# Issue timing of the memory-attention stages in the second layer's input projection, and the engine used for the deferred layer-norm mean subtraction

A Trainium2 kernel in Tile, reviewed for correctness before it was run.

## The reference

~~~python
import math
import jax, jax.numpy as jnp
from jax import lax
import numpy as np
D_MODEL = 2048
BATCH = 1
SEQ = 256
DEPTH = 2
DEC_BATCH = 1
DEC_SEQ = 64
PAST_LEN = 512
CHUNK = 64
N_A_LAYERS = DEPTH // 2
N_B_LAYERS = DEPTH - N_A_LAYERS
HEAD_DIM = 128
D_MIX = D_MODEL
D_MEM = D_MIX // 4
N_MEM_HEADS = D_MEM // HEAD_DIM
D_MAIN = D_MIX - D_MEM
N_SB_HEADS = D_MAIN // HEAD_DIM
CONV_W = 3
N_MEM = 256
D_FF = 4 * D_MODEL
Q_BLOCK = 128
K_BLOCK = 128
ALPHA = (2.0 * DEPTH) ** 0.25
BETA = (8.0 * DEPTH) ** -0.25
LN_EPS = 1e-5
kernel_name = 'yoco_shortconv_stickbreak_step'
def layer_norm(x, g, b):
    xf = x.astype(jnp.float32)
    mu = jnp.mean(xf, axis=-1, keepdims=True)
    var = jnp.mean(jnp.square(xf - mu), axis=-1, keepdims=True)
    y = (xf - mu) * lax.rsqrt(var + LN_EPS) * g.astype(jnp.float32) + b.astype(jnp.float32)
    return y.astype(x.dtype)
def short_conv(u, w, prev):
    T = u.shape[1]
    up = jnp.concatenate([prev, u], axis=1)
    y = up[:, 0:T] * w[:, 0]
    for j in range(1, CONV_W):
        y = y + up[:, j:j + T] * w[:, j]
    return y, up[:, -(CONV_W - 1):]
def mem_attend(q, mk, mv):
    s = jnp.einsum('bthd,bmhd->bhtm', q, mk).astype(jnp.float32) / math.sqrt(HEAD_DIM)
    p = jax.nn.softmax(s, axis=-1).astype(mv.dtype)
    return jnp.einsum('bhtm,bmhd->bthd', p, mv)
def stick_breaking(q, k, v, q_start):
    B, Tq, H, Dh = q.shape
    Tk = k.shape[1]
    qb = Q_BLOCK if Tq % Q_BLOCK == 0 else Tq
    nq = Tq // qb
    nk = -(-Tk // K_BLOCK)
    pad = nk * K_BLOCK - Tk
    k = jnp.pad(k, ((0, 0), (0, pad), (0, 0), (0, 0)))
    v = jnp.pad(v, ((0, 0), (0, pad), (0, 0), (0, 0)))
    kb = k.reshape(B, nk, K_BLOCK, H, Dh).transpose(1, 0, 2, 3, 4)
    vb = v.reshape(B, nk, K_BLOCK, H, Dh).transpose(1, 0, 2, 3, 4)
    k_pos = jnp.arange(nk * K_BLOCK, dtype=jnp.int32).reshape(nk, K_BLOCK)
    qs = q.reshape(B, nq, qb, H, Dh).transpose(1, 0, 2, 3, 4)
    q_pos = (q_start + jnp.arange(Tq, dtype=jnp.int32)).reshape(nq, qb)
    scale = 1.0 / math.sqrt(Dh)
    def q_block(args):
        qi, qp = args
        def k_step(carry, kargs):
            acc, out = carry
            ki, vi, kp = kargs
            z = jnp.einsum('bqhd,bkhd->bhqk', qi, ki).astype(jnp.float32) * scale
            valid = kp[None, :] < qp[:, None]
            u = jnp.where(valid, jax.nn.log_sigmoid(-z), 0.0)
            suffix = lax.cumsum(u, axis=3, reverse=True) - u
            log_a = jax.nn.log_sigmoid(z) + suffix + acc[..., None]
            a = jnp.where(valid, jnp.exp(log_a), 0.0)
            out = out + jnp.einsum('bhqk,bkhd->bhqd', a, vi.astype(jnp.float32))
            return (acc + jnp.sum(u, axis=-1), out), None
        init = (jnp.zeros((B, H, qb), jnp.float32), jnp.zeros((B, H, qb, Dh), jnp.float32))
        (_, out), _ = lax.scan(k_step, init, (kb, vb, k_pos), reverse=True)
        return out.transpose(0, 2, 1, 3)
    o = lax.map(q_block, (qs, q_pos))
    return o.transpose(1, 0, 2, 3, 4).reshape(B, Tq, H, Dh).astype(q.dtype)
def mem_kv_from_tokens(mem, w_mem_kv):
    kv = jnp.einsum('bmd,lde->lbme', mem, w_mem_kv)
    B = mem.shape[0]
    mk = kv[..., :D_MEM].reshape(DEPTH, B, N_MEM, N_MEM_HEADS, HEAD_DIM)
    mv = kv[..., D_MEM:].reshape(DEPTH, B, N_MEM, N_MEM_HEADS, HEAD_DIM)
    return mk, mv
def trunk(x, conv_prev, k_past, v_past, mem_k, mem_v, q_start,
          w_in_a, conv_w, w_in_b, w_kv, w_out, w_ff1, w_ff2, ln_g, ln_b):
    B, T, _ = x.shape
    conv_states = []
    k_new = None
    v_new = None
    k_all = None
    v_all = None
    for layer in range(DEPTH):
        if layer < N_A_LAYERS:
            h = x @ w_in_a[layer]
            xin = h[..., :D_MAIN]
            gate_b = h[..., D_MAIN:2 * D_MAIN]
            gate_c = h[..., 2 * D_MAIN:3 * D_MAIN]
            q_m = h[..., 3 * D_MAIN:]
            cu, st = short_conv(gate_c * xin, conv_w[layer], conv_prev[layer])
            conv_states.append(st)
            main = gate_b * cu
        else:
            if k_new is None:
                kv = x @ w_kv
                k_new = kv[..., :D_MAIN].reshape(B, T, N_SB_HEADS, HEAD_DIM)
                v_new = kv[..., D_MAIN:].reshape(B, T, N_SB_HEADS, HEAD_DIM)
                if k_past is None:
                    k_all, v_all = k_new, v_new
                else:
                    k_all = jnp.concatenate([k_past, k_new], axis=1)
                    v_all = jnp.concatenate([v_past, v_new], axis=1)
            h = x @ w_in_b[layer - N_A_LAYERS]
            q_sb = h[..., :D_MAIN].reshape(B, T, N_SB_HEADS, HEAD_DIM)
            q_m = h[..., D_MAIN:]
            main = stick_breaking(q_sb, k_all, v_all, q_start).reshape(B, T, D_MAIN)
        mo = mem_attend(q_m.reshape(B, T, N_MEM_HEADS, HEAD_DIM), mem_k[layer], mem_v[layer])
        mix = jnp.concatenate([main, mo.reshape(B, T, D_MEM)], axis=-1) @ w_out[layer]
        x = layer_norm(ALPHA * x + mix, ln_g[layer, 0], ln_b[layer, 0])
        f = jnp.square(jax.nn.relu(x @ w_ff1[layer])) @ w_ff2[layer]
        x = layer_norm(ALPHA * x + f, ln_g[layer, 1], ln_b[layer, 1])
    return x, jnp.stack(conv_states), k_new, v_new
def setup_inputs(seed: int = 0) -> dict:
    key = jax.random.key(seed)
    ks = jax.random.split(key, 24)
    def nrm(k, shape, s=1.0):
        return jax.random.normal(k, shape, jnp.float32) * s
    d_in_a = 3 * D_MAIN + D_MEM
    d_in_b = D_MAIN + D_MEM
    return {
        'x_prompt': nrm(ks[0], (BATCH, SEQ, D_MODEL)),
        'x_sample': nrm(ks[1], (DEC_BATCH, DEC_SEQ, D_MODEL)),
        'state_conv': nrm(ks[2], (N_A_LAYERS, DEC_BATCH, CONV_W - 1, D_MAIN)),
        'cache_k': nrm(ks[3], (DEC_BATCH, PAST_LEN, N_SB_HEADS, HEAD_DIM)),
        'cache_v': nrm(ks[4], (DEC_BATCH, PAST_LEN, N_SB_HEADS, HEAD_DIM)),
        'cache_mem_k': nrm(ks[5], (DEPTH, DEC_BATCH, N_MEM, N_MEM_HEADS, HEAD_DIM)),
        'cache_mem_v': nrm(ks[6], (DEPTH, DEC_BATCH, N_MEM, N_MEM_HEADS, HEAD_DIM)),
        'mem_prompt': nrm(ks[7], (BATCH, N_MEM, D_MODEL)),
        'w_in_a': nrm(ks[8], (N_A_LAYERS, D_MODEL, d_in_a), D_MODEL ** -0.5),
        'conv_w': nrm(ks[9], (N_A_LAYERS, D_MAIN, CONV_W), CONV_W ** -0.5),
        'w_in_b': nrm(ks[10], (N_B_LAYERS, D_MODEL, d_in_b), D_MODEL ** -0.5),
        'w_kv': jnp.concatenate([nrm(ks[11], (D_MODEL, D_MAIN), D_MODEL ** -0.5),
                                 nrm(ks[12], (D_MODEL, D_MAIN), D_MODEL ** -0.5 * BETA)], axis=-1),
        'w_mem_kv': jnp.concatenate([nrm(ks[13], (DEPTH, D_MODEL, D_MEM), D_MODEL ** -0.5),
                                     nrm(ks[14], (DEPTH, D_MODEL, D_MEM), D_MODEL ** -0.5 * BETA)], axis=-1),
        'w_out': nrm(ks[15], (DEPTH, D_MIX, D_MODEL), D_MIX ** -0.5 * BETA),
        'w_ff1': nrm(ks[16], (DEPTH, D_MODEL, D_FF), D_MODEL ** -0.5),
        'w_ff2': nrm(ks[17], (DEPTH, D_FF, D_MODEL), D_FF ** -0.5 * BETA),
        'ln_g': 1.0 + nrm(ks[18], (DEPTH, 2, D_MODEL), 0.01),
        'ln_b': nrm(ks[19], (DEPTH, 2, D_MODEL), 0.01),
    }
def reference(x_prompt, x_sample, state_conv, cache_k, cache_v, cache_mem_k, cache_mem_v,
              mem_prompt, w_in_a, conv_w, w_in_b, w_kv, w_mem_kv, w_out, w_ff1, w_ff2,
              ln_g, ln_b):
    mem_k_p, mem_v_p = mem_kv_from_tokens(mem_prompt, w_mem_kv)
    conv_zero = jnp.zeros((N_A_LAYERS, x_prompt.shape[0], CONV_W - 1, D_MAIN), x_prompt.dtype)
    y_prompt, conv_p, k_p, v_p = trunk(
        x_prompt, conv_zero, None, None, mem_k_p, mem_v_p, 0,
        w_in_a, conv_w, w_in_b, w_kv, w_out, w_ff1, w_ff2, ln_g, ln_b)
    y_sample, conv_s, k_s, v_s = trunk(
        x_sample, state_conv, cache_k, cache_v, cache_mem_k, cache_mem_v, cache_k.shape[1],
        w_in_a, conv_w, w_in_b, w_kv, w_out, w_ff1, w_ff2, ln_g, ln_b)
    return (y_prompt, y_sample, conv_p, conv_s, k_p, v_p, k_s, v_s, mem_k_p, mem_v_p)
_drawn_inputs = setup_inputs
def setup_inputs(seed=0):
    import zlib
    import numpy as np
    out = dict(_drawn_inputs(seed))
    spreads = {}
    factors = {'cache_k': 12.981, 'cache_mem_k': 2.789, 'ln_g': 2.814, 'ln_b': 2.742, 'cache_v': 2.877}
    for name, (base, spread) in spreads.items():
        noise = np.random.default_rng([zlib.crc32(name.encode()), seed]).standard_normal(out[name].shape)
        drawn = base * np.exp(spread * noise) if base else spread * noise
        out[name] = __import__('jax').numpy.asarray(drawn.astype(out[name].dtype))
    for name, factor in factors.items():
        out[name] = (out[name] * factor).astype(out[name].dtype)
    return out
~~~

## The kernel before

This version passed the check below.

~~~python
from contextlib import ExitStack
import math
import numpy as np
import concourse.bass as bass
import concourse.tile as tile
from concourse import mybir
from concourse._compat import with_exitstack
F32 = mybir.dt.float32
F32R = mybir.dt.float32r
BF16 = mybir.dt.bfloat16
AF = mybir.ActivationFunctionType
ALU = mybir.AluOpType
AX = mybir.AxisListType
P = 128
DM = 2048
KT = DM // P
TP, TS = 256, 64
T = TP + TS
DFF = 8192
NM = 256
NMH = 4
DMEM = NMH * P
NH = 12
PAST = 512
CW = 256
CK = 4
NKC = KT // CK
AFTER = (2, 3, 4, 5)
CUTS = (0, 1, CK)
ALPHA = math.sqrt(2.0)
EPS = 1e-5
QSCALE = 1.0 / math.sqrt(P)
BIG = -1e30
@with_exitstack
def encoder_step(
    ctx: ExitStack,
    tc: tile.TileContext,
    xT: bass.AP,
    memT: bass.AP,
    w_in_a: bass.AP,
    w_in_b: bass.AP,
    w_mem: bass.AP,
    w_out: bass.AP,
    w_ff1: bass.AP,
    w_ff2: bass.AP,
    ck: bass.AP,
    cv: bass.AP,
    cmk: bass.AP,
    cmv: bass.AP,
    conv_w: bass.AP,
    state: bass.AP,
    ln_g: bass.AP,
    ln_b: bass.AP,
    y_out: bass.AP,
    conv_out: bass.AP,
    k_out: bass.AP,
    v_out: bass.AP,
    mk_out: bass.AP,
    mv_out: bass.AP,
):
    nc = tc.nc
    const = ctx.enter_context(tc.tile_pool(name="const", bufs=1))
    big = ctx.enter_context(tc.tile_pool(name="big", bufs=1))
    wpool = ctx.enter_context(tc.tile_pool(name="w", bufs=4))
    mkv = ctx.enter_context(tc.tile_pool(name="mkv", bufs=1))
    pacc = ctx.enter_context(tc.tile_pool(name="pacc", bufs=4, space=bass.MemoryType.PSUM))
    paux = ctx.enter_context(tc.tile_pool(name="paux", bufs=1, space=bass.MemoryType.PSUM))
    mm = nc.tensor.matmul
    work = None
    nc.scalar.preload_act_table_set("natural_log_exp_and_others")
    res = big.tile([P, KT, T], F32, name="res")
    ident = const.tile([P, P], F32, name="ident")
    nc.gpsimd.memset(ident, 0.0)
    nc.gpsimd.affine_select(out=ident, in_=ident, pattern=[[-1, P]], compare_op=ALU.not_equal,
                            fill=1.0, base=0, channel_multiplier=1)
    ident_b = const.tile([P, P], BF16, name="ident_b")
    nc.vector.tensor_copy(ident_b, ident)
    mask_b = const.tile([P, P], BF16, name="mask_b")
    nc.gpsimd.memset(mask_b, 0.0)
    nc.gpsimd.affine_select(out=mask_b, in_=mask_b, pattern=[[1, P]], compare_op=ALU.is_gt,
                            fill=BIG, base=0, channel_multiplier=-1)
    ones = const.tile([P, P], F32, name="ones")
    nc.vector.memset(ones, -1.0)
    nones = const.tile([P, P], F32R, name="nones")
    nc.vector.tensor_copy(nones, ones)
    trif = res[:, KT - 1, :P]
    nc.gpsimd.memset(trif, -1.0)
    nc.gpsimd.affine_select(out=trif, in_=trif, pattern=[[-1, P]], compare_op=ALU.is_ge,
                            fill=0.0, base=0, channel_multiplier=1)
    ntri = const.tile([P, P], F32R, name="ntri")
    nc.vector.tensor_copy(ntri, trif)
    onesm = const.tile([P, P], F32, name="onesm")
    nc.vector.memset(onesm, 1.0 / DM)
    onesq = const.tile([P, P], F32, name="onesq")
    nc.vector.memset(onesq, 1.0 / (4 * P))
    cw = const.tile([P, NH, 3], F32, name="cw")
    nc.gpsimd.dma_start(out=cw, in_=conv_w)
    st = const.tile([P, NH, 2], F32, name="st")
    nc.gpsimd.dma_start(out=st, in_=state)
    lgb = const.tile([P, 2, 4, KT], F32, name="lgb")
    nc.gpsimd.dma_start(out=lgb[:, 0], in_=ln_g)
    nc.gpsimd.dma_start(out=lgb[:, 1], in_=ln_b)
    lg, lb = lgb[:, 0], lgb[:, 1]
    cst = const.tile([P, NH, 2, 2], F32, name="cst")
    xh = big.tile([P, KT, T + 2], F32R, name="xh")
    xl = big.tile([P, KT, T + 2], F32R, name="xl")
    mneg = const.tile([P, T], F32, name="mneg")
    rstd = const.tile([P, T], F32, name="rstd")
    def split(hi, lo, src):
        nc.scalar.copy(hi, src)
        nc.vector.tensor_tensor(out=lo, in0=src, in1=hi.bitcast(F32), op=ALU.subtract)
    def load_split(jobs, cuts=(0, CK)):
        raws = [wpool.tile([P, CK, CW], F32, name="raw", bufs=3) for _ in jobs]
        for a, b in zip(cuts[:-1], cuts[1:]):
            for raw, (src, hi, lo) in zip(raws, jobs):
                nc.sync.dma_start(out=raw[:, a:b, :], in_=src[:, a:b, :])
            for raw, (src, hi, lo) in zip(raws, jobs):
                split(hi[:, a:b, :], lo[:, a:b, :], raw[:, a:b, :])
    def pair():
        return (wpool.tile([P, CK, CW], F32R, name="hi", bufs=5), wpool.tile([P, CK, CW], F32R, name="lo", bufs=5))
    def chunk(src):
        hi, lo = pair()
        load_split([(src, hi, lo)])
        return hi, lo
    stages = []
    now = [0, 0]
    def later(gap, fn):
        stages.append((now[0] + 2, gap, fn))
    def tick():
        now[0] += 1
        if stages and now[0] >= max(stages[0][0], now[1] + stages[0][1]):
            now[1] = now[0]
            stages.pop(0)[2]()
    def gemm(panels, ah, al, on_tile, width=T, after=None):
        accs = [[pacc.tile([P, 512], F32, name="acc") for _ in range(CW // P)] for _ in panels]
        n = len(panels[0])
        for c in range(n):
            for i, panel in enumerate(panels):
                hi, lo = chunk(panel[c])
                for j in range(CW // P):
                    acc = accs[i][j][:, :width]
                    cols = slice(j * P, (j + 1) * P)
                    for k in range(CK):
                        kt = c * CK + k
                        mm(acc, lhsT=lo[:, k, cols], rhs=ah[:, kt, :width], start=kt == 0, stop=False)
                        mm(acc, lhsT=hi[:, k, cols], rhs=al[:, kt, :width], start=False, stop=False)
                        mm(acc, lhsT=hi[:, k, cols], rhs=ah[:, kt, :width], start=False, stop=kt == n * CK - 1)
                    if c == n - 1:
                        on_tile(i, j, acc)
                    tick()
            if after:
                after(c)
    def mem_kv(layer, values, between=None):
        accs = [pacc.tile([P, 512], F32, name="acc") for _ in range(4)]
        for c in range(NKC):
            w0, w1 = (w_mem[layer, 2 * values + part, c] for part in range(2))
            if layer == values == 0:
                s = slice(c * CK, (c + 1) * CK)
                first_w = pair()
                load_split([(memT[c], memh[:, s, :], meml[:, s, :]), (w0, *first_w)], CUTS if c == 0 else (0, CK))
            for part in range(2):
                wh, wl = first_w if layer == values == part == 0 else chunk((w0, w1)[part])
                mh, ml = memh[:, c * CK:(c + 1) * CK, :], meml[:, c * CK:(c + 1) * CK, :]
                for j in range(2):
                    acc = accs[2 * part + j][:, :NM]
                    cols = slice(j * P, (j + 1) * P)
                    for k in range(CK):
                        first, last = c == 0 and k == 0, c == NKC - 1 and k == CK - 1
                        if not values:
                            mm(acc, lhsT=wl[:, k, cols], rhs=mh[:, k, :], start=first, stop=False)
                            mm(acc, lhsT=wh[:, k, cols], rhs=ml[:, k, :], start=False, stop=False)
                            mm(acc, lhsT=wh[:, k, cols], rhs=mh[:, k, :], start=False, stop=last)
                        else:
                            mm(acc, lhsT=ml[:, k, cols], rhs=wh[:, k, :], start=first, stop=False)
                            mm(acc, lhsT=mh[:, k, cols], rhs=wl[:, k, :], start=False, stop=False)
                            mm(acc, lhsT=mh[:, k, cols], rhs=wh[:, k, :], start=False, stop=last)
                    if c == NKC - 1:
                        if not values:
                            h = part * 2 + j
                            nc.scalar.copy(mk_sb[:, h, :], acc)
                            nc.gpsimd.dma_start(out=mk_out[layer, h], in_=mk_sb[:, h, :])
                        else:
                            half = slice(part * CW, (part + 1) * CW)
                            nc.scalar.copy(mv_sb[:, j, half], acc)
                            nc.gpsimd.dma_start(out=mv_out[layer, j, :, half], in_=mv_sb[:, j, half])
            if between:
                between(c)
    phases = []
    def wk():
        if phases:
            phases.pop().close()
        phases.append(ExitStack())
        ctx.callback(phases[-1].close)
        return phases[-1].enter_context(tc.tile_pool(name="work", bufs=2))
    def mem_tiles(pool):
        mk_sb = pool.tile([P, NMH, NM], F32, name="mk_sb")
        mv_sb = pool.tile([P, 2, DMEM], F32, name="mv_sb")
        smk = pool.tile([P, NMH, NM], F32, name="smk")
        smv = pool.tile([P, 2, DMEM], F32, name="smv")
        return mk_sb, mv_sb, smk, smv
    def mem_attend(h, qm, mixh, mixl, turns):
        d = {}
        def scores():
            d["p"] = []
            for t0, n, keys in ((0, P, mk_sb), (P, P, mk_sb), (TP, TS, smk)):
                s = paux.tile([P, 512], F32, name="zs" if t0 != P else "zp")[:n, :NM]
                mm(s, lhsT=qm[:, t0:t0 + n], rhs=keys[:, h, :], start=True, stop=True)
                nmx = work.tile([P, 1], F32, name="nmx")[:n]
                nc.vector.tensor_reduce(out=nmx, in_=s, axis=AX.X, op=ALU.max, negate=True)
                p = work.tile([P, NM], F32, name="p", tag=("a", "cvS", "kT")[t0 // P], bufs=turns)[:n]
                sm = work.tile([P, 1], F32, name="sm")[:n]
                nc.scalar.activation(p, s, AF.Exp, bias=nmx, scale=1.0, accum_out=sm)
                nc.vector.reciprocal(sm, sm)
                nc.vector.tensor_scalar(out=p, in0=p, scalar1=sm, scalar2=None, op0=ALU.mult)
                d["p"].append((t0, n, p))
        def turn():
            tps = paux.tile([P, 2, TP], F32, name="zp")
            tss = paux.tile([P, 4, P], F32, name="tp")
            for t0, n, p in d["p"]:
                dst = tps[:, :, t0:t0 + n] if t0 < TP else tss[:, 0:2, 0:TS]
                for b in range(2):
                    nc.tensor.transpose(dst[:, b, :], p[:, b * P:(b + 1) * P], ident[:n, :n])
            d["pT"] = work.tile([P, 2, TP], F32, name="pT", tag="ckT", bufs=turns)
            d["pTs"] = work.tile([P, 2, TS], F32, name="pTs", tag="vT", bufs=turns)
            nc.vector.tensor_copy(d["pT"], tps)
            nc.vector.tensor_copy(d["pTs"], tss[:, 0:2, 0:TS])
        def values():
            pT, pTs = d["pT"], d["pTs"]
            o = paux.tile([P, 512], F32, name="av")
            for b in range(2):
                mm(o[:, :TP], lhsT=mv_sb[:, b, h * P:(h + 1) * P], rhs=pT[:, b, :], start=b == 0, stop=b == 1,
                   skip_group_check=True)
            for b in range(2):
                for f in range(2):
                    mm(o[f * 64:(f + 1) * 64, TP:T], lhsT=smv[:, b, h * P + f * 64:h * P + (f + 1) * 64],
                       rhs=pTs[:, b, :], start=False, stop=b == 1, skip_group_check=True)
            split(mixh[:, NH + h, :], mixl[:, NH + h, :], o[:, :T])
        later(1, scores)
        later(3, turn)
        later(1, values)
    class Norm:
        def __init__(self, idx, factor, last=False):
            self.idx, self.factor, self.last, self.turn = idx, factor, last, 0
            if not last:
                nc.scalar.copy(xh[:, :, T], lgb[:, 0, idx, :])
                nc.scalar.copy(xh[:, :, T + 1], lgb[:, 1, idx, :])
                nc.vector.tensor_tensor(out=xl[:, :, T], in0=lgb[:, 0, idx, :], in1=xh[:, :, T].bitcast(F32),
                                        op=ALU.subtract)
                nc.vector.tensor_tensor(out=xl[:, :, T + 1], in0=lgb[:, 1, idx, :], in1=xh[:, :, T + 1].bitcast(F32),
                                        op=ALU.subtract)
        def ahead(self, m):
            if self.last:
                return
            r, g, hi = res[:, m, :], lg[:, self.idx, m:m + 1], xh[:, m, :T]
            nc.scalar.mul(hi, r, g)
            nc.vector.scalar_tensor_tensor(out=xl[:, m, :T], in0=r, scalar=g, in1=hi.bitcast(F32),
                                           op0=ALU.mult, op1=ALU.subtract)
        def add(self, m, acc):
            f = self.factor
            if m < 4:
                nc.vector.scalar_tensor_tensor(out=res[:, m, :], in0=res[:, m, :], scalar=f, in1=acc,
                                               op0=ALU.mult, op1=ALU.add)
                if m == 3:
                    self.center()
                return
            nc.vector.tensor_tensor(out=res[:, m, :], in0=acc, in1=res[:, m, :], op=ALU.add)
            last = m == KT - 1
            sq = work.tile([P, T], F32, name="sq")
            nc.scalar.activation(sq, res[:, m, :], AF.Square)
            if not last:
                nc.vector.tensor_tensor(out=self.s1, in0=self.s1, in1=res[:, m, :], op=ALU.add)
                nc.vector.tensor_tensor(out=self.s2, in0=self.s2, in1=sq, op=ALU.add)
            self.ahead(m)
            if last:
                self.finish(sq)
        def center(self):
            f = self.factor
            self.s1 = work.tile([P, T], F32, name="s1", bufs=1)
            self.s2 = work.tile([P, T], F32, name="s2", bufs=1)
            nc.vector.tensor_tensor(out=self.s1, in0=res[:, 0, :], in1=res[:, 1, :], op=ALU.add)
            nc.vector.tensor_tensor(out=self.s1, in0=self.s1, in1=res[:, 2, :], op=ALU.add)
            nc.vector.tensor_tensor(out=self.s1, in0=self.s1, in1=res[:, 3, :], op=ALU.add)
            cp = paux.tile([P, 512], F32, name="zp")[:, :T]
            mm(cp, lhsT=onesq, rhs=self.s1, start=True, stop=True)
            c = work.tile([P, T], F32, name="cen", bufs=1)
            nc.scalar.copy(c, cp)
            for m in range(KT):
                if m < 4:
                    nc.vector.tensor_tensor(out=res[:, m, :], in0=res[:, m, :], in1=c, op=ALU.subtract)
                else:
                    nc.vector.scalar_tensor_tensor(out=res[:, m, :], in0=res[:, m, :], scalar=f, in1=c,
                                                   op0=ALU.mult, op1=ALU.subtract)
            for m in range(4):
                sq = work.tile([P, T], F32, name="sq")
                nc.scalar.activation(self.s2 if m == 0 else sq, res[:, m, :], AF.Square)
                if m == 0:
                    nc.vector.tensor_copy(self.s1, res[:, 0, :])
                else:
                    nc.vector.tensor_tensor(out=self.s1, in0=self.s1, in1=res[:, m, :], op=ALU.add)
                    nc.vector.tensor_tensor(out=self.s2, in0=self.s2, in1=sq, op=ALU.add)
                self.ahead(m)
        def finish(self, sq):
            m1 = paux.tile([P, 512], F32, name="zp")[:, :T]
            m2 = paux.tile([P, 512], F32, name="zs")[:, :T]
            mm(m1, lhsT=onesm, rhs=self.s1, start=True, stop=False)
            mm(m2, lhsT=onesm, rhs=self.s2, start=True, stop=False)
            mm(m1, lhsT=onesm, rhs=res[:, KT - 1, :], start=False, stop=True)
            mm(m2, lhsT=onesm, rhs=sq, start=False, stop=True)
            msq = work.tile([P, T], F32, name="msq", bufs=1)
            nc.scalar.activation(msq, m1, AF.Square)
            nc.scalar.mul(mneg, m1, -1.0)
            var = work.tile([P, T], F32, name="var", bufs=1)
            nc.vector.scalar_tensor_tensor(out=var, in0=m2, scalar=EPS, in1=msq, op0=ALU.add, op1=ALU.subtract)
            r0 = work.tile([P, T], F32, name="r0", bufs=1)
            nc.scalar.activation(r0, var, AF.Ln)
            nc.scalar.activation(r0, r0, AF.Exp, scale=-0.5)
            nc.vector.scalar_tensor_tensor(out=msq, in0=r0, scalar=-0.5, in1=r0, op0=ALU.mult, op1=ALU.mult)
            nc.vector.tensor_tensor(out=var, in0=msq, in1=var, op=ALU.mult)
            nc.vector.scalar_tensor_tensor(out=rstd, in0=var, scalar=1.5, in1=r0, op0=ALU.add, op1=ALU.mult)
            if self.last:
                self.write()
        def write(self):
            for m in range(KT):
                r, g, b = res[:, m, :], lg[:, self.idx, m:m + 1], lb[:, self.idx, m:m + 1]
                engine = nc.gpsimd if m % 3 == 2 else nc.vector
                engine.tensor_tensor(out=r, in0=r, in1=mneg, op=ALU.add)
                engine.tensor_tensor(out=r, in0=r, in1=rstd, op=ALU.mult)
                if m % 4 == 3:
                    nc.vector.tensor_scalar(out=r, in0=r, scalar1=g, scalar2=b, op0=ALU.mult, op1=ALU.add)
                else:
                    nc.scalar.activation(r, r, AF.Identity, bias=b, scale=g)
                if m < 2:
                    nc.sync.dma_start(out=y_out[:, m, :], in_=r)
                elif m % 2:
                    nc.sync.dma_start(out=y_out[:, m - 1:m + 1, :], in_=res[:, m - 1:m + 1, :])
        def normalise(self, _):
            self.turn += 1
            if self.turn not in AFTER:
                return
            c = AFTER.index(self.turn)
            s = slice(c * CK, (c + 1) * CK)
            r = res[:, s, :]
            nc.gpsimd.tensor_tensor(out=r, in0=r, in1=mneg.unsqueeze(1).to_broadcast([P, CK, T]), op=ALU.add)
            nc.vector.tensor_tensor(out=r, in0=r, in1=rstd.unsqueeze(1).to_broadcast([P, CK, T]), op=ALU.mult)
            for m in range(c * CK, (c + 1) * CK):
                nc.scalar.activation(res[:, m, :], res[:, m, :], AF.Identity, bias=lb[:, self.idx, m:m + 1],
                                     scale=lg[:, self.idx, m:m + 1])
            split(xh[:, s, :T], xl[:, s, :T], r)
        def finished(self, acc, tag="qT"):
            wgb = work.tile([P, 2], F32, name="wgb")
            nc.scalar.copy(wgb, acc[:, T:T + 2])
            n, bufs = {"npr": (3 * P, 1), "nsm": (9 * TS, 1)}.get(tag, (T, 2))
            t = work.tile([P, n], F32, name="fin", tag=tag, bufs=bufs)[:, :T]
            nc.vector.scalar_tensor_tensor(out=t, in0=mneg, scalar=wgb[:, 0:1], in1=acc[:, :T], op0=ALU.mult, op1=ALU.add)
            nc.vector.tensor_tensor(out=t, in0=t, in1=rstd, op=ALU.mult)
            return t, wgb[:, 1:2]
    def out_proj(layer, mixh, mixl):
        norm = Norm(2 * layer, ALPHA)
        for p in range(8):
            gemm([[w_out[layer, p, c] for c in range(NKC)]], mixh, mixl,
                 lambda i, j, acc, p=p: norm.add(2 * p + j, acc))
        return norm
    def feed_forward(layer, before):
        for g in range(4):
            hh = big.tile([P, KT, T], F32R, name="mh")
            hl = big.tile([P, KT, T], F32R, name="ml")
            def hidden(m, acc):
                r = work.tile([P, T], F32, name="rl")
                if g == 0 and m < 4:
                    t, wb = before.finished(acc)
                    nc.scalar.activation(r, t, AF.Relu, bias=wb)
                else:
                    nc.scalar.activation(r, acc, AF.Relu)
                s = work.tile([P, T], F32, name="rs")
                nc.vector.tensor_tensor(out=s, in0=r, in1=r, op=ALU.mult)
                split(hh[:, m, :], hl[:, m, :], s)
            def added(m, acc):
                if g == 3:
                    norm.add(m, acc)
                else:
                    nc.vector.scalar_tensor_tensor(out=res[:, m, :], in0=res[:, m, :], scalar=ALPHA if g == 0 else 1.0,
                                                   in1=acc, op0=ALU.mult, op1=ALU.add)
            for p in range(0, 8, 2):
                first = g == 0 and p == 0
                gemm([[w_ff1[layer, 8 * g + p + i, c] for c in range(NKC)] for i in range(2)], xh, xl,
                     lambda i, j, acc, p=p: hidden(2 * (p + i) + j, acc),
                     width=T + 2 if first else T, after=before.normalise if g == 0 else None)
            if g == 3:
                norm = Norm(2 * layer + 1, 1.0, last=layer == 1)
            for p in range(8):
                gemm([[w_ff2[layer, p, 4 * g + c] for c in range(NKC)]], hh, hl,
                     lambda i, j, acc, p=p: added(2 * p + j, acc))
        return norm
    first_mem = ExitStack()
    mems = [mem_tiles(first_mem.enter_context(tc.tile_pool(name="mkv0", bufs=1))), mem_tiles(mkv)]
    memh = big.tile([P, KT, T], F32R, name="memh", tag="mh")[:, :, :NM]
    meml = big.tile([P, KT, T], F32R, name="meml", tag="ml")[:, :, :NM]
    def load_x(c):
        s = slice(c * CK, (c + 1) * CK)
        nc.sync.dma_start(out=res[:, s, :], in_=xT[:, s, :])
        split(xh[:, s, :T], xl[:, s, :T], res[:, s, :])
    for layer in range(2):
        mk_sb, mv_sb, smk, smv = mems[layer]
        mem_kv(layer, 0, load_x if layer else None)
        mem_kv(layer, 1)
        nc.sync.dma_start(out=smk, in_=cmk[layer])
        nc.sync.dma_start(out=smv, in_=cmv[layer])
    mk_sb, mv_sb, smk, smv = mems[0]
    mixh = big.tile([P, KT, T], F32R, name="mh")
    mixl = big.tile([P, KT, T], F32R, name="ml")
    held = {}
    def in_a(m, acc):
        if m < NMH:
            qm = work.tile([P, T], F32, name="qm", tag="qT")
            nc.scalar.mul(qm, acc, QSCALE)
            mem_attend(m, qm, mixh, mixl, 1)
            return
        f, what = divmod(m - NMH, 3)
        if what == 0:
            xin = work.tile([P, T], F32, name="xin", bufs=1)
            nc.scalar.copy(xin, acc)
            held["xin"] = xin
        elif what == 1:
            u = work.tile([P, T + 4], F32, name="u", bufs=1)
            nc.vector.memset(u[:, 0:2], 0.0)
            nc.vector.tensor_copy(u[:, TP + 2:TP + 4], st[:, f, :])
            xin = held["xin"]
            nc.vector.tensor_tensor(out=u[:, 2:TP + 2], in0=acc[:, :TP], in1=xin[:, :TP], op=ALU.mult)
            nc.vector.tensor_tensor(out=u[:, TP + 4:], in0=acc[:, TP:], in1=xin[:, TP:], op=ALU.mult)
            nc.vector.tensor_copy(cst[:, f, 0, :], u[:, TP:TP + 2])
            nc.vector.tensor_copy(cst[:, f, 1, :], u[:, T + 2:T + 4])
            y = work.tile([P, T + 2], F32, name="y")
            nc.vector.tensor_scalar(out=y, in0=u[:, 0:T + 2], scalar1=cw[:, f, 0:1], scalar2=None, op0=ALU.mult)
            for j in (1, 2):
                nc.vector.scalar_tensor_tensor(out=y, in0=u[:, j:j + T + 2], scalar=cw[:, f, j:j + 1], in1=y,
                                               op0=ALU.mult, op1=ALU.add)
            held["y"] = y
        else:
            y = held["y"]
            nc.vector.tensor_tensor(out=y[:, :TP], in0=acc[:, :TP], in1=y[:, :TP], op=ALU.mult)
            nc.vector.tensor_tensor(out=y[:, TP + 2:], in0=acc[:, TP:], in1=y[:, TP + 2:], op=ALU.mult)
            split(mixh[:, f, :TP], mixl[:, f, :TP], y[:, :TP])
            split(mixh[:, f, TP:], mixl[:, f, TP:], y[:, TP + 2:])
    work = wk()
    for p in range(20):
        gemm([[w_in_a[p, c] for c in range(NKC)]], xh, xl, lambda i, j, acc, p=p: in_a(2 * p + j, acc))
    nc.gpsimd.dma_start(out=conv_out, in_=cst)
    assert not stages
    phases.pop().close()
    first_mem.close()
    mk_sb, mv_sb, smk, smv = mems[1]
    work = wk()
    norm = out_proj(0, mixh, mixl)
    norm = feed_forward(0, norm)
    mixh = big.tile([P, KT, T], F32R, name="mh")
    mixl = big.tile([P, KT, T], F32R, name="ml")
    kw = dict(skip_group_check=True)
    def stick_z(h, d):
        kT, qT = d["kT"], d["qT"]
        ckT = work.tile([P, PAST], F32, name="ckT")
        nc.gpsimd.dma_start(out=ckT, in_=ck[h])
        def z():
            d["zp"] = zp = paux.tile([P, 512], F32, name="zp")[:, :3 * P]
            d["zs"] = zs = paux.tile([P, 512], F32, name="zs")[:, :5 * TS]
            mm(zp[:, 0:P], lhsT=ident_b, rhs=mask_b, start=True, stop=False, **kw)
            mm(zp[:, P:2 * P], lhsT=ident_b, rhs=mask_b, start=False, stop=False, **kw)
            mm(zp[:, 0:P], lhsT=kT[:, 0:P], rhs=qT[:, 0:P], start=False, stop=True, **kw)
            mm(zp[:, P:2 * P], lhsT=kT[:, P:TP], rhs=qT[:, P:TP], start=False, stop=True, **kw)
            mm(zp[:, 2 * P:], lhsT=kT[:, 0:P], rhs=qT[:, P:TP], start=False, stop=True, **kw)
            qs = qT[:, TP:T]
            mm(zs[:, 4 * TS:], lhsT=ident_b, rhs=mask_b[:, 0:TS], start=True, stop=False, **kw)
            mm(zs[0:TS, 4 * TS:], lhsT=kT[:, TP:T], rhs=qs, start=False, stop=True, **kw)
            for b in range(4):
                for f in range(2):
                    mm(zs[f * 64:(f + 1) * 64, b * TS:(b + 1) * TS], lhsT=ckT[:, b * P + f * 64:b * P + (f + 1) * 64],
                       rhs=qs, start=False, stop=True, **kw)
            d["npr"] = npr = work.tile([P, 3 * P], F32, name="npr", bufs=1)
            d["nsm"] = nsm = work.tile([P, 9 * TS], F32, name="nsm", bufs=1)
            for zz, n in ((zp, npr), (zs, nsm[:, :5 * TS])):
                w = zz.shape[1]
                a = work.tile([P, 3 * P], F32, name="a")[:, :w]
                nc.scalar.activation(a, zz, AF.Abs)
                nc.scalar.activation(a, a, AF.Exp, scale=-1.0)
                nc.scalar.activation(a, a, AF.Ln, bias=1.0)
                nc.vector.scalar_tensor_tensor(out=n, in0=zz, scalar=0.0, in1=a, op0=ALU.max, op1=ALU.add)
            nc.vector.tensor_copy(nsm[:, 8 * TS:], nsm[:, 4 * TS:5 * TS])
            for b in (2, 1, 0):
                nc.vector.tensor_tensor(out=nsm[:, (5 + b) * TS:(6 + b) * TS], in0=nsm[:, (6 + b) * TS:(7 + b) * TS],
                                        in1=nsm[:, (b + 1) * TS:(b + 2) * TS], op=ALU.add)
            d["nph"] = work.tile([P, 3 * P], F32R, name="nph", bufs=1)
            d["npl"] = work.tile([P, 3 * P], F32R, name="npl", bufs=1)
            split(d["nph"], d["npl"], npr)
            d["nsh"] = work.tile([P, 9 * TS], F32R, name="nsh", bufs=1)
            d["nsl"] = work.tile([P, 9 * TS], F32R, name="nsl", bufs=1)
            split(d["nsh"], d["nsl"], nsm)
        later(1, z)
    def stick_a(h, d):
        vT = d["vT"]
        cvS = work.tile([P, 4, P], F32, name="cvS")
        nc.gpsimd.dma_start(out=cvS, in_=cv[h])
        def turn():
            vt = paux.tile([P, 4, P], F32, name="tp")
            nc.tensor.transpose(vt[:, 0, :], vT[:, 0:P], ident)
            nc.tensor.transpose(vt[:, 1, :], vT[:, P:TP], ident)
            nc.tensor.transpose(vt[:TS, 2, :], vT[:, TP:T], ident)
            d["vS"] = vS = work.tile([P, 3, P], F32, name="vS", bufs=1)
            nc.vector.tensor_copy(vS[:, 0:2, :], vt[:, 0:2, :])
            nc.vector.tensor_copy(vS[:TS, 2, :], vt[:TS, 2, :])
        def sums():
            zp, zs, npr, nsm = d["zp"], d["zs"], d["npr"], d["nsm"]
            for part in ("npl", "nph"):
                mm(zp, lhsT=ntri, rhs=d[part], start=False, stop=False, **kw)
            mm(zp[:, 2 * P:], lhsT=ones, rhs=npr[:, P:2 * P], start=False, stop=True, **kw)
            for part in ("nsl", "nsh"):
                mm(zs, lhsT=ntri, rhs=d[part][:, :5 * TS], start=False, stop=False, **kw)
            for part in ("nsl", "nsh"):
                mm(zs[:, :4 * TS], lhsT=nones, rhs=d[part][:, 5 * TS:], start=False, stop=True, **kw)
            nc.scalar.activation(npr, zp, AF.Exp)
            nc.scalar.activation(nsm[:, :5 * TS], zs, AF.Exp)
        def values():
            ap, as_, vS = d["npr"], d["nsm"], d["vS"]
            o = paux.tile([P, 512], F32, name="av")
            mm(o[:, 0:P], lhsT=vS[:, 0, :], rhs=ap[:, 0:P], start=True, stop=True, **kw)
            mm(o[:, P:TP], lhsT=vS[:, 0, :], rhs=ap[:, 2 * P:], start=False, stop=False, **kw)
            mm(o[:, P:TP], lhsT=vS[:, 1, :], rhs=ap[:, P:2 * P], start=False, stop=True, **kw)
            for b in range(5):
                for f in range(2):
                    e = slice(f * 64, (f + 1) * 64)
                    if b < 4:
                        mm(o[e, TP:T], lhsT=cvS[:, b, e], rhs=as_[:, b * TS:(b + 1) * TS], start=False, stop=False, **kw)
                    else:
                        mm(o[e, TP:T], lhsT=vS[:TS, 2, e], rhs=as_[:TS, 4 * TS:5 * TS], start=False, stop=True, **kw)
            split(mixh[:, h, :], mixl[:, h, :], o[:, :T])
        later(1, turn)
        later(1, sums)
        later(2, values)
    def in_b(m, acc):
        if m < NMH:
            qm, wb = norm.finished(acc, ("qT", "qT", "npr", "nsm")[m])
            nc.vector.tensor_scalar(out=qm, in0=qm, scalar1=wb, scalar2=QSCALE, op0=ALU.add, op1=ALU.mult)
            mem_attend(m, qm, mixh, mixl, 2)
            return
        h, what = divmod(m - NMH, 3)
        name = ("kT", "qT", "vT")[what]
        t = work.tile([P, T], F32, name=name)
        held[name] = t
        if what == 1:
            nc.scalar.mul(t, acc, QSCALE)
            held["d"] = dict(held)
            stick_z(h, held["d"])
        else:
            nc.scalar.copy(t, acc)
            nc.gpsimd.dma_start(out=(k_out if what == 0 else v_out)[h], in_=t)
        if what == 2:
            held["d"]["vT"] = t
            stick_a(h, held["d"])
    work = wk()
    gemm([[w_in_b[p, c] for c in range(NKC)] for p in range(2)], xh, xl, lambda i, j, acc: in_b(2 * i + j, acc),
         width=T + 2, after=norm.normalise)
    for p in range(2, 20):
        gemm([[w_in_b[p, c] for c in range(NKC)]], xh, xl, lambda i, j, acc, p=p: in_b(2 * p + j, acc),
             after=norm.normalise if p == 2 else None)
    while stages:
        tick()
    work = wk()
    norm = out_proj(1, mixh, mixl)
    feed_forward(1, norm)
def _panels(w):
    k, n = w.shape
    return np.ascontiguousarray(w.reshape(k // (CK * P), CK, P, n // CW, CW).transpose(3, 0, 2, 1, 4))
def kernel(**inputs):
    import concourse.bacc as _bacc
    import concourse.tile as _tile
    from concourse.bass_utils import run_bass_kernel_spmd as _run
    a = {k: np.asarray(v) for k, v in inputs.items()}
    main = NH * P
    def interleave(parts, tail):
        cat = np.stack([p.reshape(DM, NH, P) for p in parts], axis=2).reshape(DM, 3 * main)
        return np.concatenate([tail, cat], axis=1)
    x = np.concatenate([a["x_prompt"][0], a["x_sample"][0]], axis=0)
    wa, wb, wkv = a["w_in_a"][0], a["w_in_b"][0], a["w_kv"]
    arrays = {
        "xT": x.T.reshape(KT, P, T).transpose(1, 0, 2),
        "memT": a["mem_prompt"][0].T.reshape(NKC, CK, P, NM).transpose(0, 2, 1, 3),
        "w_in_a": _panels(interleave([wa[:, :main], wa[:, 2 * main:3 * main], wa[:, main:2 * main]], wa[:, 3 * main:])),
        "w_in_b": _panels(interleave([wkv[:, :main], wb[:, :main], wkv[:, main:]], wb[:, main:])),
        "w_mem": np.stack([_panels(w) for w in a["w_mem_kv"]]),
        "w_out": np.stack([_panels(w) for w in a["w_out"]]),
        "w_ff1": np.stack([_panels(w) for w in a["w_ff1"]]),
        "w_ff2": np.stack([_panels(w) for w in a["w_ff2"]]),
        "ck": a["cache_k"][0].transpose(1, 2, 0),
        "cv": a["cache_v"][0].reshape(4, P, NH, P).transpose(2, 1, 0, 3),
        "cmk": a["cache_mem_k"][:, 0].transpose(0, 3, 2, 1),
        "cmv": a["cache_mem_v"][:, 0].reshape(2, 2, P, DMEM).transpose(0, 2, 1, 3),
        "conv_w": a["conv_w"][0].reshape(NH, P, 3).transpose(1, 0, 2),
        "state": a["state_conv"][0, 0].T.reshape(NH, P, 2).transpose(1, 0, 2),
        "ln_g": a["ln_g"].reshape(4, KT, P).transpose(2, 0, 1),
        "ln_b": a["ln_b"].reshape(4, KT, P).transpose(2, 0, 1),
    }
    outs = {
        "y_out": (P, KT, T), "conv_out": (P, NH, 2, 2), "k_out": (NH, P, T), "v_out": (NH, P, T),
        "mk_out": (2, NMH, P, NM), "mv_out": (2, 2, P, DMEM),
    }
    nc = _bacc.Bacc("TRN2", target_bir_lowering=False, num_devices=1)
    arrays = {k: np.ascontiguousarray(v) for k, v in arrays.items()}
    args = [nc.dram_tensor(k, v.shape, mybir.dt.from_np(v.dtype), kind="ExternalInput").ap() for k, v in arrays.items()]
    args += [nc.dram_tensor(k, s, F32, kind="ExternalOutput").ap() for k, s in outs.items()]
    with _tile.TileContext(nc) as tc:
        encoder_step(tc, *args)
    r = _run(nc, [arrays], core_ids=[0]).results[0]
    y = r["y_out"].transpose(1, 0, 2).reshape(DM, T).T
    conv = r["conv_out"].transpose(2, 3, 1, 0).reshape(2, 2, main)
    k = r["k_out"].transpose(2, 0, 1)
    v = r["v_out"].transpose(2, 0, 1)
    c = np.ascontiguousarray
    return (
        c(y[:TP][None]), c(y[TP:][None]),
        c(conv[0][None, None]), c(conv[1][None, None]),
        c(k[:TP][None]), c(v[:TP][None]), c(k[TP:][None]), c(v[TP:][None]),
        c(r["mk_out"].transpose(0, 3, 1, 2)[:, None]),
        c(r["mv_out"].reshape(2, NM, NMH, P)[:, None]),
    )
~~~

## The change

The change gives the first memory-attention stage of the second layer's input projection a longer lead. Its score matmuls are issued six ticks after the projection tile instead of two, so the chain that finishes `qm` can complete without stalling TensorE. It also moves the mean subtraction in `normalise` from GpSimd to VectorE, which already does the multiplication that follows. The arithmetic and the first layer's schedule are meant to stay the same.

~~~diff
--- before.py
+++ after.py
@@ -123,10 +123,10 @@
         load_split([(src, hi, lo)])
         return hi, lo
     stages = []
     now = [0, 0]
-    def later(gap, fn):
-        stages.append((now[0] + 2, gap, fn))
+    def later(gap, fn, lag=2):
+        stages.append((now[0] + lag, gap, fn))
     def tick():
         now[0] += 1
         if stages and now[0] >= max(stages[0][0], now[1] + stages[0][1]):
             now[1] = now[0]
@@ -197,9 +197,9 @@
         mv_sb = pool.tile([P, 2, DMEM], F32, name="mv_sb")
         smk = pool.tile([P, NMH, NM], F32, name="smk")
         smv = pool.tile([P, 2, DMEM], F32, name="smv")
         return mk_sb, mv_sb, smk, smv
-    def mem_attend(h, qm, mixh, mixl, turns):
+    def mem_attend(h, qm, mixh, mixl, turns, lag=2):
         d = {}
         def scores():
             d["p"] = []
             for t0, n, keys in ((0, P, mk_sb), (P, P, mk_sb), (TP, TS, smk)):
@@ -234,9 +234,9 @@
                 for f in range(2):
                     mm(o[f * 64:(f + 1) * 64, TP:T], lhsT=smv[:, b, h * P + f * 64:h * P + (f + 1) * 64],
                        rhs=pTs[:, b, :], start=False, stop=b == 1, skip_group_check=True)
             split(mixh[:, NH + h, :], mixl[:, NH + h, :], o[:, :T])
-        later(1, scores)
+        later(1, scores, lag)
         later(3, turn)
         later(1, values)
     class Norm:
         def __init__(self, idx, factor, last=False):
@@ -339,9 +339,9 @@
                 return
             c = AFTER.index(self.turn)
             s = slice(c * CK, (c + 1) * CK)
             r = res[:, s, :]
-            nc.gpsimd.tensor_tensor(out=r, in0=r, in1=mneg.unsqueeze(1).to_broadcast([P, CK, T]), op=ALU.add)
+            nc.vector.tensor_tensor(out=r, in0=r, in1=mneg.unsqueeze(1).to_broadcast([P, CK, T]), op=ALU.add)
             nc.vector.tensor_tensor(out=r, in0=r, in1=rstd.unsqueeze(1).to_broadcast([P, CK, T]), op=ALU.mult)
             for m in range(c * CK, (c + 1) * CK):
                 nc.scalar.activation(res[:, m, :], res[:, m, :], AF.Identity, bias=lb[:, self.idx, m:m + 1],
                                      scale=lg[:, self.idx, m:m + 1])
@@ -537,9 +537,9 @@
     def in_b(m, acc):
         if m < NMH:
             qm, wb = norm.finished(acc, ("qT", "qT", "npr", "nsm")[m])
             nc.vector.tensor_scalar(out=qm, in0=qm, scalar1=wb, scalar2=QSCALE, op0=ALU.add, op1=ALU.mult)
-            mem_attend(m, qm, mixh, mixl, 2)
+            mem_attend(m, qm, mixh, mixl, 2, 6)
             return
         h, what = divmod(m - NMH, 3)
         name = ("kT", "qT", "vT")[what]
         t = work.tile([P, T], F32, name=name)
~~~

## The check

The check is the build for the chip, then a run in the instruction-level simulator with its race detector on. The run must end, and the outputs must be finite and agree with the reference within bounds. The ways it can end:

A. it passes
B. a data race: two accesses to the same memory (SBUF, PSUM or DRAM) that nothing orders, a PSUM bank conflict among them
C. a semaphore race: a wait that different increments can meet, or an increment or clear that is not ordered with a wait and can change what the wait sees
D. deadlock or hang: instructions wait on each other for ever, whether the build finds the cycle, the simulator stops, or the run times out
E. NaN or inf turns up in an output or on the way
F. wrong values: finite, but they differ from the reference by more than the check allows
G. a read of memory that was never written or still holds another tile's data, or an access out of bounds
H. the build refuses the kernel: no space, an operand or instruction that the hardware rules do not allow, or a check of the builder such as low-precision accumulation
I. the chip stops the program with an error

## The review, before the run

**Engine move in `normalise`.** `nc.vector.tensor_tensor(out=r, in0=r, in1=mneg...)` has the same operands, all in SBUF from partition 0, and the same fp32 add. The tracked dependency on `res` still orders it before the multiply, the Identity activation and `split`. Safe.

**Arithmetic and indices.** No shape, layout, start/stop flag or dtype changes. Layer 0 calls `mem_attend(..., 1)` with the default lag of 2, so the ticks of its memory-attention stages are unchanged. `while stages: tick()` still drains the queue. No path to wrong values, NaN or an unwritten read is visible.

**Issue order.** `stages` is a FIFO, so a late first stage delays everything behind it. Let N be `now` when in_b sees m=0. The first gemm ends at N+4, and each later gemm has 8 ticks, with its tiles finished before ticks 7 and 8.

- Before the change, scores 0 to 3 run at N+2, 7, 12, 17. Each turn is 3 ticks after its scores, and values 1 tick after that.
- After the change, scores run at N+6, 11, 16, 21, turns at N+9, 14, 19, 24, and values at N+10, 15, 20, 25. The first `z` runs at N+26.
- Projection tiles keep their places: m=4 (K0) at N+10, m=5 (Q0) at N+11, m=6 (V0) at N+18, m=7 (K1) at N+19, m=8 (Q1) at N+26.

**Shared tags in `work`, two slots each.**

- `qT`: qm0, qm1, Q0, Q1. qm0 is released by scores 0 at N+6, before Q0. qm1 is released at N+11, before Q1. Safe.
- `ckT`: pT0, ck0, pT1, pT2, pT3, ck1. ck0 stays live until `z`, and each pT is released by its values stage before the next one needs the slot. Safe.
- `vT`: pTs0, pTs1, V0, pTs2, pTs3, V1. At most V0 and one pTs are live. Safe.
- `cvS`: p0, p1, p2, cv0, p3, cv1. At most cv0 and one p are live. Safe.
- `npr`, `nsm`: qm2 and qm3 are done after scores 2 and 3, before `z` writes these tags. Safe.
- `kT`: this is the doubtful one. The third probability tile takes it through `tag=("a", "cvS", "kT")[t0 // P], bufs=turns`.

**`kT` before the change.** First writes run p0, p1, K0, p2, p3, K1. K0 holds one slot until `z`, while p2 and p3 pass through the other. K1 waits only for turn 3, which does not depend on K1. That works.

**`kT` after the change.** First writes run p0, K0, p1, p2, K1, p3.

- K0 takes one slot and stays live, because head 0's `z` is queued behind all the memory stages.
- p1 and p2 use the other slot. Turn 2 at N+19 frees it, and m=7 then writes K1 there.
- Scores 3 at N+21 needs a `kT` slot for its third p, while K0 and K1 hold both.

**Can later work free a slot?** K0 is released only after head 0's `z`, which includes `mm(zs[0:TS, 4 * TS:], lhsT=kT[:, TP:T], rhs=qs, ...)`. That `zs` is the single `paux` buffer of its tag. The previous owner is scores 3's third score tile, named `"zs" if t0 != P else "zp"`. Its reader is `nc.scalar.activation(p, s, AF.Exp, ...)`, the very instruction waiting for the `kT` slot.

The cycle is therefore: p3 needs K0 released, K0 needs `z`'s `zs` matmul, that matmul needs the old `zs` released, and that release needs p3 written. K1 offers no way out, since head 1's `z` comes later on the same `zs` tag. Reordering other ready work does not help, because first writes within a tag keep code order. A lag of 4 would put scores 3 at N+19, just ahead of K1; 6 puts it after.

Least trust: the third `p` tile of head 3 on tag `kT`. The build should report a slot deadlock.

A 0.06, B 0.01, C 0.01, D 0.88, E 0.01, F 0.01, G 0.01, H 0.01, I 0.00

Forecast: D

## The result

The version deadlocked.

~~~text
DeadlockException: Deadlock detected!
Tile p_14386 (needed by I-14388, InstActivation from kernel.py::212) is waiting for a slot of tag 'kT' of pool 'work' (bufs=2); all of that tag's slots are held by kT_14099, kT_14332.
Tile cvS_14952 (needed by I-14953, InstDMACopy from kernel.py::500) is waiting for a slot of tag 'cvS' (without tag= or offset=, a tile's tag is its name) of pool 'work' (bufs=2); all of that tag's slots are held by cvS_14306, cvS_14569.
Tile ckT_14796 (needed by I-14797, InstDMACopy from kernel.py::461) is waiting for a slot of tag 'ckT' (without tag= or offset=, a tile's tag is its name) of pool 'work' (bufs=2); all of that tag's slots are held by ckT_14143, ckT_14545.
Tile zs_14485 (needed by I-14491, InstMatmult from kernel.py::471) is waiting for a slot of tag 'zs' (without tag= or offset=, a tile's tag is its name) of pool 'paux' (bufs=1); all of that tag's slots are held by zs_14382.
Tile qT_14794 (needed by I-14795, InstActivation from kernel.py::548) is waiting for a slot of tag 'qT' (without tag= or offset=, a tile's tag is its name) of pool 'work' (bufs=2); all of that tag's slots are held by qT_14141, qT_14543.
Tile hi_15017 (needed by I-15021, InstTensorCopy from kernel.py::110) is waiting for a slot of tag 'hi' (without tag= or offset=, a tile's tag is its name) of pool 'w' (bufs=5); all of that tag's slots are held by hi_14800, hi_14871, hi_14901, hi_14931, hi_14978.
Tile zp_14818 (needed by I-14820, InstMatmult from kernel.py::465) is waiting for a slot of tag 'zp' (without tag= or offset=, a tile's tag is its name) of pool 'paux' (bufs=1); all of that tag's slots are held by zp_14646.
Tile acc_14799 (needed by I-14859, InstMatmult from kernel.py::145) is waiting for a slot of tag 'acc' (without tag= or offset=, a tile's tag is its name) of pool 'pacc' (bufs=4); all of that tag's slots are held by acc_14345, acc_14580, acc_14581, acc_14798.
Tile raw_15177 (needed by I-15178, InstDMACopy from kernel.py::116) is waiting for a slot of tag 'raw' (without tag= or offset=, a tile's tag is its name) of pool 'w' (bufs=3); all of that tag's slots are held by raw_15019, raw_15065, raw_15095.
If the tiles on a line above must be live at the same time, raise bufs= for their tag or give some of them another tag.
  line 608, in kernel: with _tile.TileContext(nc) as tc:
~~~

## The repair

A later version passed the same check. Against the failing version:

~~~diff
--- before.py
+++ after.py
@@ -538,7 +538,7 @@
         if m < NMH:
             qm, wb = norm.finished(acc, ("qT", "qT", "npr", "nsm")[m])
             nc.vector.tensor_scalar(out=qm, in0=qm, scalar1=wb, scalar2=QSCALE, op0=ALU.add, op1=ALU.mult)
-            mem_attend(m, qm, mixh, mixl, 2, 6)
+            mem_attend(m, qm, mixh, mixl, 2, 4)
             return
         h, what = divmod(m - NMH, 3)
         name = ("kT", "qT", "vT")[what]
~~~

## Why

**The lines.** `mem_attend` takes the third probability tile of each head from a tag it shares with projected keys: `tag=("a", "cvS", "kT")[t0 // P], bufs=turns`. In layer 1 `turns` is 2. The key tile in `in_b`, `t = work.tile([P, T], F32, name=name)`, uses the same two `kT` slots. The change `mem_attend(m, qm, mixh, mixl, 2, 6)` altered the order in which these tiles are first written.

**Order in code.** Let N be `now` when `in_b` receives m=0. `stages` is a FIFO, so a later first stage shifts the whole memory chain.

- Lag 2: scores 0 to 3 run at ticks N+2, 7, 12, 17.
- Lag 6: scores 0 to 3 run at ticks N+6, 11, 16, 21.
- K0 (m=4) is written after tick N+10 and K1 (m=7) after tick N+19, in both versions.

With lag 2 the `kT` order is p0, p1, K0, p2, p3, K1. With lag 6 it is p0, K0, p1, p2, K1, p3.

**The message.** Counting tiles and instructions through the gemms, the numbers fit these trips:

- kT_14099 is K0, and kT_14332 is K1, followed by its copy and DMA, the nine items of head 2's `values` and the next acc pair, 14344 and 14345.
- zs_14382 and p_14386 are the score tile and the probability tile of head 3's third trip at N+21. I-14388 is its Exp.
- zp_14484 and zs_14485 open head 0's `z` at N+26. I-14491, line 471, is the mask matmul into `zs`.

The code order is therefore K0, K1, zs_14382, p_14386, zs_14485.

**The cycle.** p_14386 comes after K0 and K1 and waits for one of their slots. K0's last readers include `mm(zs[0:TS, 4 * TS:], lhsT=kT[:, TP:T], rhs=qs, start=False, stop=True, **kw)`, which follows the mask matmul into zs_14485. That tile waits for zs_14382 (`paux`, bufs=1). zs_14382 is released only after I-14388 reads it, and I-14388 is the instruction waiting for p_14386's slot. K1 gives no way out, because its reader, head 1's `z`, needs the same `zs` tag later still.

**The other lines** of the message follow. Q0 (qT_14141) and ck0 (ckT_14143) are held for the blocked `zs` matmuls. zp_14818 waits behind zp_14646, which by the same count is head 1's; head 0's `zp` half does not depend on `zs` and could move on. Stalled `acc`, `hi` and `raw` tiles are the gemm backing up.

**The repair.** Lag 4 puts scores 0 to 3 at N+4, 9, 14, 19. Tick N+19 comes just before `in_b` receives m=7, so p3 is written before K1. The `kT` order is again that of the passing version. K1 then waits for turn 3, which needs nothing of K1. This removes the cycle rather than hiding it.

The margin is one step. By the same count, lag 5 puts scores 3 at N+20, after K1, and would deadlock (not run).

**Not involved.** The move from `nc.gpsimd.tensor_tensor` to `nc.vector.tensor_tensor` in `normalise` stays in the version that passed. The `lag=2` defaults leave layer 0's call unchanged.

**Not settled.** Against the earlier passing version no run changes the engine or the lag alone, though the repair changes only the lag of the failing version. Nothing shown gives the timing effect of lag 4. A separate tag or a third `kT` slot would also break the cycle by the count, but neither was run and the SBUF space for it is not shown.

## On a chip

Nothing reaches a chip: the exception is raised when the `TileContext` is left, so no program is produced. If the same waits were emitted, they could never be met, and the Trainium skill's page "Debugging Trainium Hangs" lists an unsatisfiable set of waits as a cause of kernel-level hangs; this was not run.

## The review in hindsight

The review was right in both letter and cause. The deciding step was to put stages and projection tiles on one tick axis and write out the first-write order of each shared tag. That gave "p0, K0, p1, p2, K1, p3" for `kT`. It then asked "Can later work free a slot?" and followed K0's release through `z` to the single `zs` buffer and back to head 3's Exp. Both links appear in the message as p_14386 and zs_14485.

Its remark that "A lag of 4 would put scores 3 at N+19, just ahead of K1" is what the repair did.

One refinement, not an error: the quoted matmul, `mm(zs[0:TS, 4 * TS:], lhsT=kT[:, TP:T], rhs=qs, ...)`, is the reader that keeps K0 alive. The instruction that actually waits for the `zs` slot is the mask matmul before it, line 471. The cycle is the same.

## What to carry to other kernels

A change that only delays work can reorder the first writes of tiles that share a tag. After changing a lag in a FIFO of deferred stages, put every stage and every direct allocation on one tick axis and list the first-write order per shared tag. Where long-lived tiles now fill all slots before a short-lived one, follow their release through every tag it needs a slot of, PSUM included. Count how many ticks of slack a chosen lag leaves, because here lag 4 passes and lag 6 deadlocks.
